# A change to a kernel

A Trainium2 kernel in Tile. Each change is traced through the code before it is run; then its result is given, and at the end why.

## The reference

~~~python
import math
import jax, jax.numpy as jnp
from jax import lax
import numpy as np
D_MODEL = 2048
BATCH = 1
SEQ = 256
DEPTH = 1
LRU_WIDTH = D_MODEL
LRU_HEADS = 16
LRU_HEAD_DIM = LRU_WIDTH // LRU_HEADS
CONV_W = 4
LRU_C = 8.0
HEAD_DIM = 128
N_Q_HEADS = 16
N_KV_HEADS = 4
GQA_GROUP = N_Q_HEADS // N_KV_HEADS
WINDOW = 128
ATTN_WIDTH = N_Q_HEADS * HEAD_DIM
KV_WIDTH = N_KV_HEADS * HEAD_DIM
N_BRANCHES = 2
C_IN = 2 * LRU_WIDTH + ATTN_WIDTH + 2 * KV_WIDTH + N_BRANCHES * D_MODEL
SPLITS = tuple(np.cumsum([LRU_WIDTH, LRU_WIDTH, ATTN_WIDTH, KV_WIDTH, KV_WIDTH]).tolist())
FFN_HIDDEN = int(math.ceil(8 * D_MODEL / 3 / 256) * 256)
N_MOD = 6
EPS = 1e-6
kernel_name = "hybrid_rglru_swa_sink_adaln_block"
def rms_norm(x, g):
    xf = x.astype(jnp.float32)
    inv = lax.rsqrt(jnp.mean(xf * xf, axis=-1, keepdims=True) + EPS)
    return (xf * inv).astype(x.dtype) * g
def modulate(h, shift, scale):
    return h * (1 + scale) + shift
def causal_depthwise_conv(u, w, b):
    S = u.shape[1]
    up = jnp.pad(u, ((0, 0), (CONV_W - 1, 0), (0, 0)))
    out = b
    for k in range(CONV_W):
        out = out + up[:, k:k + S, :] * w[k]
    return out
def rg_lru(u, wa, ba, wx, bx, lam):
    B, S, C = u.shape
    uh = u.reshape(B, S, LRU_HEADS, LRU_HEAD_DIM)
    r = jax.nn.sigmoid(jnp.einsum('bshi,hij->bshj', uh, wa).reshape(B, S, C) + ba)
    i = jax.nn.sigmoid(jnp.einsum('bshi,hij->bshj', uh, wx).reshape(B, S, C) + bx)
    log_a = -LRU_C * r.astype(jnp.float32) * jax.nn.softplus(-lam.astype(jnp.float32))
    a = jnp.exp(log_a)
    beta = jnp.sqrt(-jnp.expm1(2.0 * log_a))
    inp = beta * (i * u).astype(jnp.float32)
    def combine(left, right):
        a1, b1 = left
        a2, b2 = right
        return a1 * a2, a2 * b1 + b2
    _, h = lax.associative_scan(combine, (a, inp), axis=1)
    return h.astype(u.dtype)
def sliding_window_attention(q, k, v, sinks):
    B, S = q.shape[0], q.shape[1]
    nb = S // WINDOW
    qb = q.reshape(B, nb, WINDOW, N_KV_HEADS, GQA_GROUP, HEAD_DIM)
    kb = k.reshape(B, nb, WINDOW, N_KV_HEADS, HEAD_DIM)
    vb = v.reshape(B, nb, WINDOW, N_KV_HEADS, HEAD_DIM)
    pad = ((0, 0), (1, 0), (0, 0), (0, 0), (0, 0))
    kw = jnp.concatenate([jnp.pad(kb, pad)[:, :-1], kb], axis=2)
    vw = jnp.concatenate([jnp.pad(vb, pad)[:, :-1], vb], axis=2)
    s = jnp.einsum('bnqhgd,bnkhd->bnhgqk', qb, kw).astype(jnp.float32) * (HEAD_DIM ** -0.5)
    qi = jnp.arange(WINDOW)[:, None]
    kk = jnp.arange(2 * WINDOW)[None, :]
    band = (kk > qi) & (kk <= qi + WINDOW)
    blk = jnp.arange(nb)[:, None, None]
    valid = band[None] & (blk * WINDOW + kk[None] - WINDOW >= 0)
    s = jnp.where(valid[None, :, None, None], s, -jnp.inf)
    sink = sinks.astype(jnp.float32).reshape(N_KV_HEADS, GQA_GROUP)[None, None, :, :, None, None]
    m = jnp.maximum(jnp.max(s, axis=-1, keepdims=True), sink)
    p = jnp.exp(s - m)
    denom = jnp.sum(p, axis=-1, keepdims=True) + jnp.exp(sink - m)
    p = (p / denom).astype(v.dtype)
    o = jnp.einsum('bnhgqk,bnkhd->bnqhgd', p, vw)
    return o.reshape(B, S, ATTN_WIDTH)
def setup_inputs(seed: int = 0) -> dict:
    key = jax.random.key(seed)
    ks = jax.random.split(key, 24)
    f32 = jnp.float32
    def nrm(k, shape, scale):
        return jax.random.normal(k, shape, f32) * scale
    a0 = jax.random.uniform(ks[11], (DEPTH, LRU_WIDTH), f32, 0.9, 0.999)
    p0 = a0 ** (1.0 / LRU_C)
    lru_lambda = jnp.log(p0) - jnp.log1p(-p0)
    return {
        "x": nrm(ks[0], (BATCH, SEQ, D_MODEL), 1.0),
        "c": nrm(ks[1], (BATCH, D_MODEL), 1.0),
        "ada_w": nrm(ks[2], (DEPTH, D_MODEL, N_MOD * D_MODEL), D_MODEL ** -0.5),
        "ada_b": nrm(ks[3], (DEPTH, N_MOD * D_MODEL), 0.01),
        "norm1_g": 1.0 + nrm(ks[4], (DEPTH, D_MODEL), 0.02),
        "w_in": nrm(ks[5], (DEPTH, D_MODEL, C_IN), D_MODEL ** -0.5),
        "b_in": nrm(ks[6], (DEPTH, C_IN), 0.01),
        "conv_w": nrm(ks[7], (DEPTH, CONV_W, LRU_WIDTH), CONV_W ** -0.5),
        "conv_b": nrm(ks[8], (DEPTH, LRU_WIDTH), 0.01),
        "lru_wa": nrm(ks[9], (DEPTH, LRU_HEADS, LRU_HEAD_DIM, LRU_HEAD_DIM), LRU_HEAD_DIM ** -0.5),
        "lru_ba": nrm(ks[10], (DEPTH, LRU_WIDTH), 0.01),
        "lru_wx": nrm(ks[12], (DEPTH, LRU_HEADS, LRU_HEAD_DIM, LRU_HEAD_DIM), LRU_HEAD_DIM ** -0.5),
        "lru_bx": nrm(ks[13], (DEPTH, LRU_WIDTH), 0.01),
        "lru_lambda": lru_lambda,
        "sinks": nrm(ks[14], (DEPTH, N_Q_HEADS), 0.5),
        "w_lru_out": nrm(ks[15], (DEPTH, LRU_WIDTH, D_MODEL), LRU_WIDTH ** -0.5),
        "w_attn_out": nrm(ks[16], (DEPTH, ATTN_WIDTH, D_MODEL), ATTN_WIDTH ** -0.5),
        "w_o": nrm(ks[17], (DEPTH, D_MODEL, D_MODEL), D_MODEL ** -0.5),
        "norm2_g": 1.0 + nrm(ks[18], (DEPTH, D_MODEL), 0.02),
        "w_ffn_in": nrm(ks[19], (DEPTH, D_MODEL, 2 * FFN_HIDDEN), D_MODEL ** -0.5),
        "w_ffn_out": nrm(ks[20], (DEPTH, FFN_HIDDEN, D_MODEL), FFN_HIDDEN ** -0.5),
        "final_g": 1.0 + nrm(ks[21], (D_MODEL,), 0.02),
    }
def reference(x, c, ada_w, ada_b, norm1_g, w_in, b_in, conv_w, conv_b, lru_wa, lru_ba,
              lru_wx, lru_bx, lru_lambda, sinks, w_lru_out, w_attn_out, w_o, norm2_g,
              w_ffn_in, w_ffn_out, final_g):
    B, S, _ = x.shape
    c_act = jax.nn.silu(c)
    for l in range(DEPTH):
        mod = (c_act @ ada_w[l] + ada_b[l])[:, None, :]
        sh1, sc1, g1, sh2, sc2, g2 = jnp.split(mod, N_MOD, axis=-1)
        h = modulate(rms_norm(x, norm1_g[l]), sh1, sc1)
        proj = h @ w_in[l] + b_in[l]
        u, lru_gate, q, k, v, mix_gates = jnp.split(proj, SPLITS, axis=-1)
        u = causal_depthwise_conv(u, conv_w[l], conv_b[l])
        y_lru = rg_lru(u, lru_wa[l], lru_ba[l], lru_wx[l], lru_bx[l], lru_lambda[l])
        y_lru = y_lru * jax.nn.gelu(lru_gate, approximate=True)
        y_attn = sliding_window_attention(
            q.reshape(B, S, N_Q_HEADS, HEAD_DIM),
            k.reshape(B, S, N_KV_HEADS, HEAD_DIM),
            v.reshape(B, S, N_KV_HEADS, HEAD_DIM),
            sinks[l])
        gate_lru, gate_attn = jnp.split(jax.nn.sigmoid(mix_gates), N_BRANCHES, axis=-1)
        merged = gate_lru * (y_lru @ w_lru_out[l]) + gate_attn * (y_attn @ w_attn_out[l])
        x = x + g1 * (merged @ w_o[l])
        h2 = modulate(rms_norm(x, norm2_g[l]), sh2, sc2)
        gate, up = jnp.split(h2 @ w_ffn_in[l], 2, axis=-1)
        x = x + g2 * ((jax.nn.silu(gate) * up) @ w_ffn_out[l])
    return rms_norm(x, final_g)
_drawn_inputs = setup_inputs
def setup_inputs(seed=0):
    import zlib
    import numpy as np
    out = dict(_drawn_inputs(seed))
    spreads = {}
    factors = {'ada_b': 2.782,
     'norm1_g': 4.259,
     'b_in': 4.816,
     'conv_b': 5.821,
     'lru_ba': 40.35,
     'lru_bx': 27.97,
     'sinks': 7.97,
     'norm2_g': 4.583,
     'final_g': 7.701}
    for name, (base, spread) in spreads.items():
        noise = np.random.default_rng([zlib.crc32(name.encode()), seed]).standard_normal(out[name].shape)
        drawn = base * np.exp(spread * noise) if base else spread * noise
        out[name] = __import__('jax').numpy.asarray(drawn.astype(out[name].dtype))
    for name, factor in factors.items():
        out[name] = (out[name] * factor).astype(out[name].dtype)
    return out
~~~

## The kernel

This version passes the check below. Parts that the changes do not touch are left out, as marked.

~~~python
import math
from contextlib import ExitStack
import concourse.bass as bass
import concourse.tile as tile
from concourse import mybir
from concourse.masks import make_identity
from concourse._compat import with_exitstack
F32 = mybir.dt.float32
F32R = mybir.dt.float32r
AF = mybir.ActivationFunctionType
ALU = mybir.AluOpType
AX = mybir.AxisListType
PSUM = bass.MemoryType.PSUM
P = 128
D = 2048
S = 256
NK = D // P
HID = 5632
NH = HID // P
EPS = 1e-6
NEG = -1.0e30
QK = 128 ** -0.5
CH = 1024
V_C, V_N1, V_N2 = 0, 16, 32
V_BIN = 48
V_CW = V_BIN + 88
V_CB = V_CW + 64
V_BA, V_BX, V_LAM = V_CB + 16, V_CB + 32, V_CB + 48
V_ADA = V_CB + 64
V_SINK = V_ADA + 96
NV = V_SINK + 16
SL_U, SL_LG, SL_Q, SL_K, SL_V, SL_GL, SL_GA = 0, 4, 8, 12, 13, 14, 18
ADA_T = (0, 1, 2, 3, 4)
PIECES = ((0, 3), (3, 7), (7, 11), (11, 16))
AHEAD, N_HI, N_LO, N_ADA, N_B4 = 6, 4, 3, 2, 23
SLACK = 1.5
T_PE, T_DVE, T_ACT, T_DMA = 2.62 / 1024, 1.13 / 1024, 0.95 / 1024, 1.46 / 1024
@with_exitstack
def hybrid_layer(
    ctx: ExitStack, tc, vecs, x_t, c_row, ada_t, ada_g, w_in, bv_row, lru_w, w_lru, w_att, w_o,
    w_f1, w_f2a, w_f2b, w_f2c, fg_row, out,
):
    nc = tc.nc
    ctx.enter_context(tc.manual_schedule())
    const = ctx.enter_context(tc.tile_pool(name="const", bufs=1))
    wp = ctx.enter_context(tc.tile_pool(name="wp", bufs=1))
    hp = ctx.enter_context(tc.tile_pool(name="hp", bufs=2))
    bp = ctx.enter_context(tc.tile_pool(name="bp", bufs=N_B4))
    ap_ = ctx.enter_context(tc.tile_pool(name="ap", bufs=1))
    sp = ctx.enter_context(tc.tile_pool(name="sp", bufs=2))
    ps_w = ctx.enter_context(tc.tile_pool(name="ps_w", bufs=4, space=PSUM))
    ps_m = ctx.enter_context(tc.tile_pool(name="ps_m", bufs=4, space=PSUM))
    dp = ctx.enter_context(tc.tile_pool(name="dp", bufs=1, space=bass.MemoryType.DRAM))
    used = {"b4": 0, "m": 0}
    room = {"b4": N_B4 - 1, "m": 4}
    def free(b4=0, m=0):
        used["b4"] -= b4
        used["m"] -= m
    def b4(name, dt=F32, shape=(4, S)):
        used["b4"] += 1
        return bp.tile([P, *shape], dt, tag="b4", name=name)
    def wtile(name):
        return ps_w.tile([P, 2, S], F32, tag="w", name=name)
    def mtile(name):
        used["m"] += 1
        return ps_m.tile([P, 512], F32, tag="m", name=name)
    def f32(ap):
        return ap.bitcast(F32)
    def rows(t):
        return slice(t * P, (t + 1) * P)
    c_ = [b4(f"c{i}", F32, (CH,)) for i in range(2)]
    for i in range(2):
        nc.sync.dma_start(c_[i][0:1, :], c_row[:, i * CH:(i + 1) * CH])
    vec = const.tile([P, NV], F32, name="vec")
    nc.sync.dma_start(vec, vecs)
    def load_x(name):
        ts = []
        for q in range(4):
            t = b4(f"{name}{q}")
            nc.sync.dma_start(t, x_t[:, 4 * q:4 * q + 4, :])
            ts.append(t)
        return ts
    xT = load_x("xT")
    ones = const.tile([P, P], F32, name="ones")
    nc.vector.memset(ones, 1.0)
    cact = const.tile([P, NK], F32, name="cact")
    nc.scalar.activation(cact, vec[:, V_C:V_C + NK], AF.Silu)
    crow = ap_.tile([P, D], F32, tag="pal", name="crow")
    for i in range(4):
        ps = mtile(f"c_ps{i}")
        nc.tensor.matmul(
            ps, lhsT=ones[0:1, :], rhs=c_[i // 2][0:1, (i % 2) * 512:(i % 2 + 1) * 512], start=True, stop=True
        )
        nc.scalar.activation(crow[:, i * 512:(i + 1) * 512], ps, AF.Silu)
    free(b4=2, m=4)
    ident = const.tile([P, P], F32, name="ident")
    make_identity(nc, ident)
    mask = const.tile([P, 256], F32, name="mask")
    nc.vector.memset(mask, 0.0)
    nc.gpsimd.affine_select(
        out=mask[:, 0:P], in_=mask[:, 0:P], compare_op=ALU.is_gt, fill=NEG, base=0,
# ... lines 102 to 107 left out
    eps_t = const.tile([P, 1], F32, name="eps_t")
    nc.vector.memset(eps_t, EPS)
    clock = {"pe": 0.0, "dve": 0.0, "act": 0.0, "dma": 0.0}
    def charge(dve=0.0, act=0.0):
        clock["dve"] = max(clock["dve"], clock["pe"]) + dve
        clock["act"] = max(clock["act"], clock["pe"]) + act
    def load_time(cols):
        clock["dma"] = max(clock["dma"], clock["pe"]) + cols * T_DMA
        return clock["dma"] + 2
    posts = []
    sides = []
    def run_posts():
        for g in list(posts):
            try:
                charge(*next(g))
            except StopIteration:
                posts.remove(g)
    class Side:
        def __init__(self, gen, most=1):
            self.gen, self.most = gen, most
            self.cost = next(gen)
        def fits(self):
            c = self.cost
            return all(n == 0 or used[k] + n <= room[k] for k, n in zip(("b4", "m"), c[2:4])) and (len(c) < 5 or c[4]())
        def advance(self, force=False):
            if self.cost is None or not (force or self.fits()):
                return False
            charge(*self.cost[:2])
            self.cost = next(self.gen, None)
            return True
        def finish(self):
            while self.cost is not None:
                if not self.advance():
                    clock["pe"] += 1
    def run_sides(end):
        for s in sides:
            for _ in range(s.most):
                if s.cost is None:
                    break
                if max(clock["dve"], clock["pe"]) + s.cost[0] > end + SLACK:
                    if s.fits():
                        return
                    break
                if max(clock["act"], clock["pe"]) + s.cost[1] > end + SLACK or not s.advance():
                    break
    items = []
    live = {}
    at = {"load": 0, "hi": 0, "lo": 0}
    def do_load(i):
        src, cols = items[i][0], items[i][1]
        raw = wp.tile([P, CH], F32, tag="raw", name=f"raw{i}", bufs=AHEAD - 1)
        nc.sync.dma_start(raw[:, :cols], src)
        live[i] = [raw, None, None, load_time(cols)]
    def do_hi(i):
        cols, keep = items[i][1], items[i][4]
        if keep:
            hi = b4(f"hi{i}", F32R, (CH,))
        else:
            hi = wp.tile([P, CH], F32R, tag="hi", name=f"hi{i}", bufs=N_HI)
        nc.scalar.copy(hi[:, :cols], live[i][0][:, :cols])
        clock["act"] = max(clock["act"], live[i][3])
        charge(0, cols * T_ACT)
        live[i][1], live[i][3] = hi, clock["act"]
    def do_lo(i):
        cols, keep = items[i][1], items[i][4]
        if keep:
            lo = b4(f"lo{i}", F32R, (CH,))
        else:
            lo = wp.tile([P, CH], F32R, tag="lo", name=f"lo{i}", bufs=N_LO)
        raw, hi = live[i][0], live[i][1]
        nc.vector.tensor_tensor(lo[:, :cols], raw[:, :cols], f32(hi[:, :cols]), op=ALU.subtract)
        clock["dve"] = max(clock["dve"], live[i][3])
        charge(cols * T_DVE, 0)
        live[i][2], live[i][3] = lo, clock["dve"]
        live[i][0] = None
    def upto(what, fn, n):
        while at[what] < min(n, len(items)):
            fn(at[what])
            at[what] += 1
    def step(i):
        _, cols, mm, post, _, weight = items[i]
        run_posts()
        upto("load", do_load, i + AHEAD)
        upto("hi", do_hi, i + N_HI)
        upto("lo", do_lo, i + N_LO)
        _, hi, lo, t = live.pop(i)
        clock["pe"] = max(clock["pe"], t)
        end = clock["pe"] + cols * T_PE * weight
        mm(hi, lo)
        run_sides(end)
        clock["pe"] = end
        if post is not None:
            posts.append(post())
    def mm3(ps, l, r, start, stop):
        (lh, ll), (rh, rl) = l, r
        nc.tensor.matmul(ps, lhsT=lh, rhs=rh, start=start, stop=False, skip_group_check=True)
        nc.tensor.matmul(ps, lhsT=lh, rhs=rl, start=False, stop=False, skip_group_check=True)
        nc.tensor.matmul(ps, lhsT=ll, rhs=rh, start=False, stop=stop, skip_group_check=True)
    def add_slab(slab, name, act, k0, k1, post, in_rows=False, before=None):
        banks = []
        def products(a, b):
            def go(hi, lo):
                if a == k0:
                    if before is not None:
                        before()
                    banks.extend(wtile(f"{name}_{k0}_{i}") for i in range(2))
                for kt in range(a, b):
                    first, last = kt == k0, kt == k1 - 1
                    ah, al = act(kt)
                    c0 = (kt - a) * 512
                    if in_rows:
                        w = (hi[:, c0:c0 + 512], lo[:, c0:c0 + 512])
                        for t in range(2):
                            mm3(
                                banks[t].rearrange("p j n -> p (j n)"), (ah[:, rows(t)], al[:, rows(t)]), w, first, last
                            )
                    else:
                        for f in range(4):
                            cs = slice(c0 + f * P, c0 + (f + 1) * P)
                            mm3(
                                banks[f // 2][:, f % 2, :], (hi[:, cs], lo[:, cs]), (ah, al), first and f % 2 == 0, last
                            )
            return go
        for a in range(k0, k1, 2):
            b = min(a + 2, k1)
            items.append((
                slab[:, a * 512:b * 512], (b - a) * 512, products(a, b), (lambda: post(banks)) if b == k1 else None,
                False, 1,
            ))
    modc = const.tile([P, 6, NK], F32, name="modc")
    def ada_cols(todo, first=()):
        got = {}
        def fetch(i):
            if i < len(first):
                raws = first[i]
            elif i < len(todo):
                raw = wp.tile([P, D], F32, tag="araw", name=f"aw{todo[i][0]}_{todo[i][1]}", bufs=N_ADA)
                nc.sync.dma_start(raw, ada_t[ADA_T.index(todo[i][0]), todo[i][1]])
                raws = [raw]
            else:
                return
            got[i] = raws, load_time(D)
        yield 0, 0
        for i in range(N_ADA - 1):
            fetch(i)
        for i, (m, kt) in enumerate(todo):
            yield D * T_DVE + 0.1, 0, 0, 0, lambda: got[i][1] < clock["pe"] + 1.5
            fetch(i + N_ADA - 1)
            raws = got.pop(i)[0]
            v = V_ADA + m * NK + kt
            start, dst = vec[:, v:v + 1], modc[:, m, kt:kt + 1]
            n = D // len(raws)
            for j, r in enumerate(raws):
                nc.vector.tensor_tensor_reduce(
                    out=r, in0=r, in1=crow[:, j * n:(j + 1) * n], op0=ALU.mult, op1=ALU.add, scale=1.0,
                    scalar=start, accum_out=dst,
                )
                start = dst
            if m in (1, 4):
                g = (V_N1 if m == 1 else V_N2) + kt
                nc.vector.scalar_tensor_tensor(dst, dst, 1.0, vec[:, g:g + 1], op0=ALU.add, op1=ALU.mult)
            if m == 0:
                yield from modulated(kt)
    h_hi = hp.tile([P, NK, S], F32R, tag="h", name="h_hi")
    h_lo = hp.tile([P, NK, S], F32R, tag="h", name="h_lo")
    def hact(kt):
        while kt not in h_done:
            if not ada.advance():
                clock["pe"] += 1
        return h_hi[:, kt, :], h_lo[:, kt, :]
    normed = {}
    def x_norm(q, rx):
        nc.vector.tensor_tensor(xT[q], xT[q], rx.unsqueeze(1).broadcast_to([P, 4, S]), op=ALU.mult)
        normed[q] = True
    h_done = set()
    def modulated(kt):
        q = kt // 4
        if q not in normed:
            yield 1.13, 0
            x_norm(q, rx)
        yield 0, 0.9
        tj = sp.tile([P, S], F32, tag="t2", name=f"hx{kt}")
        nc.scalar.activation(
            tj, xT[q][:, kt % 4, :], AF.Identity, bias=modc[:, 0, kt:kt + 1], scale=modc[:, 1, kt:kt + 1],
        )
        nc.scalar.copy(h_hi[:, kt, :], tj)
        yield 0.33, 0
        nc.vector.tensor_tensor(h_lo[:, kt, :], tj, f32(h_hi[:, kt, :]), op=ALU.subtract)
        h_done.add(kt)
        if len(h_done) == NK:
            free(b4=4)
    START = [s + g for g in range(4) for s in (SL_U, SL_LG)] + [SL_K, SL_V] + list(range(SL_Q, SL_Q + 4))
    ready = set()
    acc = {}
    def start_post(i, s):
        def post(banks):
            if i == 0:
                acc[s] = b4(f"acc{s}")
            a = acc[s]
            if i > 0:
                for b in range(2):
                    a2 = a[:, 2 * b:2 * b + 2, :]
                    nc.vector.tensor_tensor(a2, banks[b], a2, op=ALU.add)
                yield 1.2, 0
            elif s == SL_V:
                for b in range(2):
                    nc.vector.tensor_tensor(
                        a[:, 2 * b:2 * b + 2, :], banks[b], bvb.rearrange("p (j n) -> p j n", n=S), op=ALU.add
                    )
                yield 1.2, 0
            else:
                for f in range(4):
                    v = V_BIN + 4 * s + f
                    nc.scalar.activation(a[:, f, :], banks[f // 2][:, f % 2, :], AF.Identity, bias=vec[:, v:v + 1])
                yield 0, 1.6
            if i == 0 and s == SL_V:
                free(b4=1)
            if i == len(PIECES) - 1:
                ready.add(s)
        return post
    def piece_ready(i):
        k0, k1 = PIECES[i]
        def before():
            if i == len(PIECES) - 1:
                sides[:0] = mix
        return before
    for i, (k0, k1) in enumerate(PIECES):
        for s in START:
            add_slab(
                w_in[s], f"wi{s}", hact, k0, k1, start_post(i, s), s == SL_V,
                piece_ready(i) if s == START[0] else None,
            )
    items[1], items[2] = items[2], items[1]
    bcs = {}
    def ada_rows():
        got = []
        def fetch(c):
            if c < NK:
                raw = wp.tile([P, D], F32, tag="araw", name=f"ag{c}", bufs=N_ADA)
                nc.sync.dma_start(raw, ada_g[c])
                got.append((raw, load_time(D)))
        yield 0, 0
        fetch(0)
        pa = ap_.tile([P, D], F32, tag="pal", name="pa")
        for kt in range(NK):
            yield D * T_DVE, 0, 0, 0, lambda: got[kt][1] < clock["pe"] + 1.5
            fetch(kt + 1)
            raw = got[kt][0]
            if kt == 0:
                nc.vector.tensor_scalar(pa, raw, cact[:, 0:1], None, op0=ALU.mult)
            else:
                nc.vector.scalar_tensor_tensor(pa, raw, cact[:, kt:kt + 1], pa, op0=ALU.mult, op1=ALU.add)
        for c in range(4):
            yield 0.6, 0
            b = V_ADA + 5 * NK + 4 * c
            dg = sp.tile([P, 4, P], F32, tag="t2", name=f"dg{c}")
            nc.vector.tensor_tensor(
                dg, ident.unsqueeze(1).broadcast_to([P, 4, P]), vec[:, b:b + 4].unsqueeze(2).broadcast_to([P, 4, P]),
                op=ALU.mult,
            )
            yield 0, 0, 0, 1
            pb = mtile(f"pb{c}")
            cs = slice(c * 512, (c + 1) * 512)
            nc.tensor.matmul(pb, lhsT=ones, rhs=pa[:, cs], start=True, stop=False)
            nc.tensor.matmul(pb, lhsT=ones, rhs=dg.rearrange("p j n -> p (j n)"), start=False, stop=True)
            yield 0, 0.55
            nc.scalar.copy(pa[:, cs], pb)
            free(m=1)
        bcs[5] = pa
    nsp = const.tile([P, NK], F32, name="nsp")
    psp = const.tile([P, NK], F32, name="psp")
    def decay(_):
        lam = vec[:, V_LAM:V_LAM + NK]
        e_ = sp.tile([P, NK], F32, tag="sm", name="e_")
        z_ = sp.tile([P, NK], F32, tag="sm2", name="z_")
        w_ = sp.tile([P, NK], F32, tag="sm3", name="w_")
# ... lines 384 to 386 left out
        yield 0, 1.5
        nc.scalar.activation(z_, z_, AF.Exp, scale=-1.0)
        yield 1, 0
        nc.vector.tensor_scalar(w_, z_, 2.0, None, op0=ALU.add)
        nc.vector.reciprocal(w_, w_)
        nc.vector.tensor_tensor(z_, z_, w_, op=ALU.mult)
        nc.vector.tensor_tensor(w_, z_, z_, op=ALU.mult)
# ... lines 394 to 407 left out
    def lru(g):
# ... lines 409 to 427 left out
        def sigmoids():
            for ps, dst, i, vb in waiting:
                for j in range(2):
                    h = 4 * g + 2 * i + j
                    nc.scalar.activation(dst[:, 2 * i + j, :], ps[:, j, :], AF.Sigmoid, bias=vec[:, vb + h:vb + h + 1])
            waiting.clear()
            free(m=2)
        for i in range(2):
# ... lines 436 to 438 left out
            for w, dst, vb in ((0, r, V_BA), (1, ig, V_BX)):
                ps = mtile(f"lr{g}{w}{i}").rearrange("p (j n) -> p j n", n=S)
                for j in range(2):
# ... lines 442 to 444 left out
                    )
                waiting.append((ps, dst, i, vb))
        free(b4=1)
        yield 0, 1.4
# ... lines 449 to 470 left out
        free(b4=5)
# ... lines 472 to 476 left out
        free(b4=1)
        y_hi[g], y_lo[g] = yh, yl
    at_hi, at_lo = {}, {}
    def attention(g):
# ... lines 481 to 485 left out
        for blk in range(2):
# ... lines 487 to 509 left out
            mx = sp.tile([P, 4], F32, tag="mx", name=f"mx{g}{blk}")
            nm = sp.tile([P, 4], F32, tag="nm", name=f"nm{g}{blk}")
            den = sp.tile([P, 4], F32, tag="den", name=f"den{g}{blk}")
            es = sp.tile([P, 4], F32, tag="es", name=f"es{g}{blk}")
# ... lines 514 to 535 left out
            for kb in range(blk + 1):
                pT = sp.tile([P, 512], F32, tag="t2", name=f"pT{g}{blk}{kb}")
# ... lines 538 to 551 left out
        free(b4=2)
        at_hi[g], at_lo[g] = oh, ol
    def mixers(todo):
        for f, g in todo:
            yield from f(g)
    gl, ga, m_hi, m_lo = {}, {}, {}, {}
    def gate_post(s, i, to):
        def post(banks):
            dst = b4(f"gate{s}")
            for f in range(4):
                b = V_BIN + 4 * s + f
                nc.scalar.activation(dst[:, f, :], banks[f // 2][:, f % 2, :], AF.Sigmoid, bias=vec[:, b:b + 1])
            to[i] = dst
            yield 0, 1.8
        return post
    def lru_post(s):
        def post(banks):
            if s == 3:
                free(b4=8)
            for i in range(2):
                a2 = gl[s][:, 2 * i:2 * i + 2, :]
                nc.vector.tensor_tensor(a2, banks[i], a2, op=ALU.mult)
            yield 1.2, 0
        return post
# ... lines 576 to 592 left out
    def force(g):
        return any([m.advance() for m in mix])
    def of(his, los, until=None):
        def act(kt):
            g = kt // 4
            while until is not None and g not in los:
                assert until(g), (used, [x.cost for x in mix])
            while until is None and g not in los:
                run_posts()
            return his[kt // 4][:, kt % 4, :], los[kt // 4][:, kt % 4, :]
        return act
# ... lines 604 to 613 left out
    x1d = dp.tile([S, D], F32, name="x1d")
# ... lines 615 to 638 left out
    def x_first():
        ada.finish()
    for s in range(4):
        add_slab(w_o[s], f"wo{s}", mact, 0, NK, o_post(s), before=x_first if s == 3 else None)
    def rows_of(s, t):
        pt = mtile(f"ptx{s}{t}")
        for j in range(4):
            nc.tensor.transpose(pt[:, j * P:(j + 1) * P], x1T[s][:, j, rows(t)], ident)
        return pt
    def rows_out(s, t, pt):
        xr = b4(f"xr{s}{t}", F32, (512,))
        nc.scalar.copy(xr, pt)
        nc.sync.dma_start(x1d[rows(t), s * 512:(s + 1) * 512], xr)
        free(b4=1, m=1)
    h2 = {}
    def second_norm():
# ... lines 655 to 659 left out
        hh = h2["hi"] = hp.tile([P, NK, S], F32R, tag="h", name="h2_hi")
        hl = h2["lo"] = hp.tile([P, NK, S], F32R, tag="h", name="h2_lo")
        ps = mtile("r2_ps")[:, 0:S]
# ... lines 663 to 665 left out
        sq = b4("sq3")
# ... lines 667 to 675 left out
        nc.scalar.activation(r2, ps, AF.Sqrt, bias=eps_t, scale=1.0 / D)
        nc.vector.reciprocal(r2, r2)
        free(m=1)
# ... lines 679 to 682 left out
        def scaled(p):
            for kt in (2 * p, 2 * p + 1):
                xk = x1T[kt // 4][:, kt % 4, :]
                nc.vector.scalar_tensor_tensor(xk, xk, modc[:, 4, kt:kt + 1], r2, op0=ALU.mult, op1=ALU.mult)
        def high(p):
            for kt in (2 * p, 2 * p + 1):
                nc.scalar.activation(
                    hh[:, kt, :], x1T[kt // 4][:, kt % 4, :], AF.Identity, bias=modc[:, 3, kt:kt + 1]
                )
        def low(p):
            for kt in (2 * p, 2 * p + 1):
                nc.vector.scalar_tensor_tensor(
                    hl[:, kt, :], x1T[kt // 4][:, kt % 4, :], modc[:, 3, kt:kt + 1], f32(hh[:, kt, :]),
                    op0=ALU.add, op1=ALU.subtract,
                )
        def rest():
            pts = []
            for p in range(NK // 2):
                if p < 4:
                    rows_out(2 + p // 2, p % 2, rows_of(2 + p // 2, p % 2))
                for stage, ahead in ((low, 1), (scaled, 3), (high, 2)):
                    if p + ahead < NK // 2:
                        stage(p + ahead)
                yield 1.33, 1.4
# ... lines 707 to 716 left out
    def gate_f_post(s):
        def post(banks):
            sg = silu[s] = b4(f"sg{s}")
            for i in range(2):
                nc.scalar.activation(sg[:, 2 * i:2 * i + 2, :], banks[i], AF.Silu)
            yield 0, 1.1
        return post
# ... lines 724 to 743 left out
    def last_first():
        ada_ffn.finish()
        x2 = fin["x2"] = hp.tile([P, 2, D], F32, tag="h", name="x2")
        fin["fg"] = hp.tile([P, D], F32, tag="h", name="fgb")
        fin["ss"] = const.tile([P, 2, 4], F32, name="ss3")
        for n in range(3):
            for t in range(2):
                pool, tag = ((ps_w, "w"), (ps_m, "m"))[n // 2]
                fin[t, n] = pool.tile([P, 512], F32, tag=tag, name=f"pf{t}{n}")
    def fetch_last():
        yield 0, 0
        nc.sync.dma_start(fin["fg"], fg_row.partition_broadcast(P))
        for t in range(2):
            yield 0, 0
            nc.sync.dma_start(fin["x2"][:, t, :], x1d[rows(t), :])
    def out_products(jobs, t2=(0, 1), hold=None, after=None):
        def go(hi, lo):
            if hold is not None:
                hold.extend((hi, lo, j) for j in jobs)
# ... lines 763 to 780 left out
    def residual(t, n):
        x2, ds_ = fin["x2"][:, t, n * 512:(n + 1) * 512], slice(n * 512, (n + 1) * 512)
        y = sp.tile([P, 512], F32, tag="t2", name=f"y{t}{n}")
        nc.vector.tensor_tensor(y, fin[t, n], bcs[5][:, ds_], op=ALU.mult)
        nc.vector.tensor_tensor(x2, y, x2, op=ALU.add)
        yield
        nc.scalar.activation(y, x2, AF.Square, accum_out=fin["ss"][:, t, n:n + 1])
    def first_blocks():
        for n in range(3):
            for t in range(2):
                g = residual(t, n)
                next(g)
                yield 1.2, 0
                next(g, None)
                yield 0, 0.7
        for t in range(2):
            x2 = fin["x2"][:, t, :3 * 512]
            nc.vector.tensor_tensor(x2, x2, fin["fg"][:, :3 * 512], op=ALU.mult)
            yield 1.7, 0
    for kt in range(0, NH, 2):
        for i in range(2):
            items.append((w_f2a[kt + i], CH, out_products([(kt + i, 0, 0), (kt + i, 1, 512)]), None, False, 1))
        items.append((
            w_f2b[kt // 2], CH, out_products([(kt, 2, 0), (kt + 1, 2, 512)]),
            first_blocks if kt == NH - 2 else None, False, 1,
        ))
    N_HOLD = 4
    held = []
    def finish(t):
        for _ in residual(t, 3):
            pass
        st = sp.tile([P, 1], F32, tag="st", name=f"st3{t}")
        nc.vector.tensor_reduce(st, fin["ss"][:, t, :], axis=AX.X, op=ALU.add)
        r = sp.tile([P, 1], F32, tag="r3", name=f"r3{t}")
        nc.scalar.activation(r, st, AF.Sqrt, bias=eps_t, scale=1.0 / D)
        nc.vector.reciprocal(r, r)
        x2, fg, o = fin["x2"][:, t, :], fin["fg"], out[rows(t), :]
        nc.scalar.activation(x2[:, :1024], x2[:, :1024], AF.Copy, scale=r)
        nc.sync.dma_start(o[:, :1024], x2[:, :1024])
        nc.vector.scalar_tensor_tensor(x2[:, 1536:], x2[:, 1536:], r, fg[:, 1536:], op0=ALU.mult, op1=ALU.mult)
        nc.vector.tensor_scalar(x2[:, 1024:1536], x2[:, 1024:1536], r, None, op0=ALU.mult)
        nc.sync.dma_start(o[:, 1024:], x2[:, 1024:])
    def last_rows():
        for hi, lo, j in held:
            out_products([j], (1,))(hi, lo)
    for kt in range(0, NH, 2):
        late = kt >= NH - 2 * N_HOLD
        items.append((
            w_f2c[kt // 2], CH,
            out_products(
                [(kt, 3, 0), (kt + 1, 3, 512)], (0,) if late else (0, 1), held if late else None,
                last_rows if kt == NH - 2 else None,
            ),
            None, late, 0.5 if late else 1,
        ))
    todo = iter([(decay, 0)] + [(f, g) for f in (lru, attention) for g in range(4)])
    mix = [Side(mixers(todo)) for _ in range(2)]
    ada_ffn = Side(ada_rows())
    cols = [(m, kt) for kt in range(NK) for m in (1, 0)] + [(m, kt) for m in (2, 4, 3) for kt in range(NK)]
    first = []
    for i in range(4):
        parts = []
        for j in range(2):
            n = 2 * i + j
            r = wp.tile([P, CH], F32, tag="raw", name=f"af{n}", bufs=AHEAD - 1) if n < 5 else b4(f"af{n}", F32, (CH,))
            nc.sync.dma_start(r, ada_t[ADA_T.index(cols[i][0]), cols[i][1], :, j * CH:(j + 1) * CH])
            parts.append(r)
        first.append(parts)
    upto("load", do_load, AHEAD - 1)
    ada = Side(ada_cols(cols, first), 2)
    sides.append(ada)
    sqx = []
    for q in range(4):
        sq = b4(f"sqx{q}")
        nc.scalar.activation(sq, xT[q], AF.Square)
        sqx.append(sq)
    rx_ps = mtile("rx_ps")[:, 0:S]
    for kt in range(NK):
        nc.tensor.matmul(rx_ps, lhsT=ones, rhs=sqx[kt // 4][:, kt % 4, :], start=kt == 0, stop=kt == NK - 1)
    rx = const.tile([P, S], F32, name="rx")
    nc.scalar.activation(rx, rx_ps, AF.Sqrt, bias=eps_t, scale=1.0 / D)
    free(b4=7, m=1)
    ada.advance(True)
    ada.advance(True)
    nc.vector.reciprocal(rx, rx)
    x_norm(0, rx)
    while 0 not in h_done:
        ada.advance(True)
    upto("hi", do_hi, N_HI - 1)
    while 1 not in h_done:
        ada.advance(True)
    bvb = b4("bvb", F32, (512,))
    nc.sync.dma_start(bvb, bv_row.partition_broadcast(P))
    clock.update(pe=0.0, dve=0.0, act=0.0, dma=0.0)
    for i in range(len(items)):
        step(i)
    finish(0)
    finish(1)
def _layout(i):
    import numpy as np
    f = lambda n: np.asarray(i[n])
    col = lambda v: v.reshape(-1, P).T
    def slabs(w):
        n = w.shape[1] // 512
        return w.reshape(NK, P, n, 512).transpose(2, 1, 0, 3).reshape(n, P, NK * 512)
    def pairs(w):
        return w.reshape(NH // 2, 2, P, 512).transpose(0, 2, 1, 3).reshape(NH // 2, P, CH)
    ada_w, ada_b = f("ada_w")[0], f("ada_b")[0]
    vecs = np.concatenate(
        [col(f("c")[0]), col(f("norm1_g")[0]), col(f("norm2_g")[0]), col(f("b_in")[0])]
        + [col(f("conv_w")[0, k]) for k in range(4)]
        + [col(f("conv_b")[0]), col(f("lru_ba")[0]), col(f("lru_bx")[0]), col(f("lru_lambda")[0]), col(ada_b)]
        + [np.broadcast_to(f("sinks")[0], (P, 16))],
        axis=1,
    )
    a_t = np.stack([ada_w[:, m * D:(m + 1) * D].T.reshape(NK, P, D) for m in ADA_T])
    lru = np.stack([f("lru_wa")[0], f("lru_wx")[0]]).reshape(2, 4, 4, P, P).transpose(1, 3, 0, 2, 4)
    w2 = f("w_ffn_out")[0]
    made = {
        "vecs": vecs, "x_t": f("x")[0].T.reshape(NK, P, S).transpose(1, 0, 2), "c_row": f("c"), "ada_t": a_t, "ada_g": ada_w[:, 5 * D:].reshape(NK, P, D),
        "w_in": slabs(f("w_in")[0]), "bv_row": f("b_in")[0, 6656:7168], "lru_w": lru,
        "w_lru": slabs(f("w_lru_out")[0]), "w_att": slabs(f("w_attn_out")[0]), "w_o": slabs(f("w_o")[0]),
        "w_f1": slabs(f("w_ffn_in")[0]), "w_f2a": w2[:, :CH].reshape(NH, P, CH),
        "w_f2b": pairs(w2[:, CH:CH + 512]), "w_f2c": pairs(w2[:, CH + 512:]),
        "fg_row": f("final_g"),
    }
    return {k: np.ascontiguousarray(v) for k, v in made.items()}
def kernel(**inputs):
    import concourse.bacc as _bacc
    from concourse.bass_utils import run_bass_kernel_spmd as _run
    nc = _bacc.Bacc("TRN2", target_bir_lowering=False, num_devices=1)
    arrays, args = {}, []
    for name, a in _layout(inputs).items():
        arrays[f"in_{name}_dram"] = a
        args.append(
            nc.dram_tensor(f"in_{name}_dram", a.shape, mybir.dt.from_np(a.dtype), kind="ExternalInput").ap()
        )
    args.append(nc.dram_tensor("out_dram", (S, D), F32, kind="ExternalOutput").ap())
    with tile.TileContext(nc) as tc:
        hybrid_layer(tc, *args)
    r = _run(nc, [arrays], core_ids=[0])
    return r.results[0]["out_dram"].reshape(1, S, D)
~~~

## The check

Each version is built for the chip and then run in the instruction-level simulator with its race detector on. The run must end, and the outputs must be finite and agree with the reference within bounds. A version can fail by a data race, a semaphore race, a deadlock, NaN or inf, wrong values, a read of memory that it has not written, or a refusal by the build. The simulator fills memory that was never written with NaN and refuses most reads of bytes that still belong to an earlier tile. Tile gives a tile its slot at its first write; tiles of one tag take their slots in the order in which the code first writes them, while other ready work may be reordered; a deadlock over slots is found when the kernel is built.

## Change 1, to the kernel above

~~~diff
--- before.py
+++ after.py
@@ -32,12 +32,14 @@
 SL_U, SL_LG, SL_Q, SL_K, SL_V, SL_GL, SL_GA = 0, 4, 8, 12, 13, 14, 18
 ADA_T = (0, 1, 2, 3, 4)
 PIECES = ((0, 3), (3, 7), (7, 11), (11, 16))
-AHEAD, N_HI, N_LO, N_ADA, N_B4 = 6, 4, 3, 2, 23
-SLACK = 1.5
+AHEAD, N_HI, N_LO, N_ADA, N_B4 = 6, 4, 3, 4, 23
+SLACK, LATE = 2.0, 1.5
+N_SPARE, N_WARM = 3, 6
+ADA_K = ((1, 0), (0, 0), (1, 1))
 T_PE, T_DVE, T_ACT, T_DMA = 2.62 / 1024, 1.13 / 1024, 0.95 / 1024, 1.46 / 1024
 @with_exitstack
 def hybrid_layer(
-    ctx: ExitStack, tc, vecs, x_t, c_row, ada_t, ada_g, w_in, bv_row, lru_w, w_lru, w_att, w_o,
+    ctx: ExitStack, tc, vecs, x_t, c_row, ada_k, ada_t, ada_g, w_in, bv_row, lru_w, w_lru, w_att, w_o,
     w_f1, w_f2a, w_f2b, w_f2c, fg_row, out,
 ):
     nc = tc.nc
@@ -83,16 +85,12 @@
     xT = load_x("xT")
     ones = const.tile([P, P], F32, name="ones")
     nc.vector.memset(ones, 1.0)
+    warm = mtile("warm")
+    for _ in range(N_WARM):
+        nc.tensor.matmul(warm[:, 0:P], lhsT=ones, rhs=ones, start=True, stop=True)
+    free(m=1)
     cact = const.tile([P, NK], F32, name="cact")
     nc.scalar.activation(cact, vec[:, V_C:V_C + NK], AF.Silu)
-    crow = ap_.tile([P, D], F32, tag="pal", name="crow")
-    for i in range(4):
-        ps = mtile(f"c_ps{i}")
-        nc.tensor.matmul(
-            ps, lhsT=ones[0:1, :], rhs=c_[i // 2][0:1, (i % 2) * 512:(i % 2 + 1) * 512], start=True, stop=True
-        )
-        nc.scalar.activation(crow[:, i * 512:(i + 1) * 512], ps, AF.Silu)
-    free(b4=2, m=4)
     ident = const.tile([P, P], F32, name="ident")
     make_identity(nc, ident)
     mask = const.tile([P, 256], F32, name="mask")
@@ -135,6 +133,9 @@
             charge(*self.cost[:2])
             self.cost = next(self.gen, None)
             return True
+        def finish_to(self, there):
+            while not there():
+                assert self.advance(True)
         def finish(self):
             while self.cost is not None:
                 if not self.advance():
@@ -235,67 +236,82 @@
                 False, 1,
             ))
     modc = const.tile([P, 6, NK], F32, name="modc")
-    def ada_cols(todo, first=()):
-        got = {}
-        def fetch(i):
-            if i < len(first):
-                raws = first[i]
-            elif i < len(todo):
-                raw = wp.tile([P, D], F32, tag="araw", name=f"aw{todo[i][0]}_{todo[i][1]}", bufs=N_ADA)
-                nc.sync.dma_start(raw, ada_t[ADA_T.index(todo[i][0]), todo[i][1]])
-                raws = [raw]
+    class Halves:
+        def __init__(self, srcs):
+            self.srcs, self.got, self.n, self.own = srcs, [], 0, 0
+            self.spare = lambda: False
+        def fetch(self):
+            while self.n < len(self.srcs):
+                if self.own < N_ADA:
+                    t = wp.tile([P, CH], F32, tag="araw", name=f"aw{self.n}", bufs=N_ADA)
+                    self.own += 1
+                    kind = "own"
+                elif self.spare():
+                    t = b4(f"aw{self.n}", F32, (CH,))
+                    kind = "b4"
+                else:
+                    return
+                nc.sync.dma_start(t, self.srcs[self.n])
+                self.n += 1
+                self.got.append((t, kind, load_time(CH)))
+        def here(self):
+            return bool(self.got) and self.got[0][2] < clock["pe"] + LATE
+        def take(self):
+            t, kind, _ = self.got.pop(0)
+            if kind == "own":
+                self.own -= 1
             else:
-                return
-            got[i] = raws, load_time(D)
+                free(b4=1)
+            return t
+    cols_done = set()
+    def ada_cols(todo, halves):
         yield 0, 0
-        for i in range(N_ADA - 1):
-            fetch(i)
-        for i, (m, kt) in enumerate(todo):
-            yield D * T_DVE + 0.1, 0, 0, 0, lambda: got[i][1] < clock["pe"] + 1.5
-            fetch(i + N_ADA - 1)
-            raws = got.pop(i)[0]
+        for m, kt in todo:
             v = V_ADA + m * NK + kt
             start, dst = vec[:, v:v + 1], modc[:, m, kt:kt + 1]
-            n = D // len(raws)
-            for j, r in enumerate(raws):
+            for j in range(2):
+                if not halves.got:
+                    halves.fetch()
+                yield CH * T_DVE + 0.1, 0, 0, 0, halves.here
+                r = halves.take()
                 nc.vector.tensor_tensor_reduce(
-                    out=r, in0=r, in1=crow[:, j * n:(j + 1) * n], op0=ALU.mult, op1=ALU.add, scale=1.0,
+                    out=r, in0=r, in1=crow[:, j * CH:(j + 1) * CH], op0=ALU.mult, op1=ALU.add, scale=1.0,
                     scalar=start, accum_out=dst,
                 )
                 start = dst
+                halves.fetch()
             if m in (1, 4):
                 g = (V_N1 if m == 1 else V_N2) + kt
                 nc.vector.scalar_tensor_tensor(dst, dst, 1.0, vec[:, g:g + 1], op0=ALU.add, op1=ALU.mult)
-            if m == 0:
-                yield from modulated(kt)
+            cols_done.add((m, kt))
     h_hi = hp.tile([P, NK, S], F32R, tag="h", name="h_hi")
     h_lo = hp.tile([P, NK, S], F32R, tag="h", name="h_lo")
     def hact(kt):
         while kt not in h_done:
-            if not ada.advance():
+            if not hmod.advance() and not ada.advance():
                 clock["pe"] += 1
         return h_hi[:, kt, :], h_lo[:, kt, :]
-    normed = {}
-    def x_norm(q, rx):
+    normed = set()
+    h_done = set()
+    def x_norm(q):
         nc.vector.tensor_tensor(xT[q], xT[q], rx.unsqueeze(1).broadcast_to([P, 4, S]), op=ALU.mult)
-        normed[q] = True
-    h_done = set()
-    def modulated(kt):
-        q = kt // 4
-        if q not in normed:
-            yield 1.13, 0
-            x_norm(q, rx)
-        yield 0, 0.9
-        tj = sp.tile([P, S], F32, tag="t2", name=f"hx{kt}")
-        nc.scalar.activation(
-            tj, xT[q][:, kt % 4, :], AF.Identity, bias=modc[:, 0, kt:kt + 1], scale=modc[:, 1, kt:kt + 1],
-        )
-        nc.scalar.copy(h_hi[:, kt, :], tj)
-        yield 0.33, 0
-        nc.vector.tensor_tensor(h_lo[:, kt, :], tj, f32(h_hi[:, kt, :]), op=ALU.subtract)
-        h_done.add(kt)
-        if len(h_done) == NK:
-            free(b4=4)
+        normed.add(q)
+    def modulated():
+        for kt in range(NK):
+            q = kt // 4
+            if q not in normed:
+                yield 1.13, 0
+                x_norm(q)
+            yield 0, 0.9, 0, 0, lambda: {(0, kt), (1, kt)} <= cols_done
+            tj = sp.tile([P, S], F32, tag="t2", name=f"hx{kt}")
+            nc.scalar.activation(
+                tj, xT[q][:, kt % 4, :], AF.Identity, bias=modc[:, 0, kt:kt + 1], scale=modc[:, 1, kt:kt + 1],
+            )
+            nc.scalar.copy(h_hi[:, kt, :], tj)
+            yield 0.33, 0
+            nc.vector.tensor_tensor(h_lo[:, kt, :], tj, f32(h_hi[:, kt, :]), op=ALU.subtract)
+            h_done.add(kt)
+        free(b4=4)
     START = [s + g for g in range(4) for s in (SL_U, SL_LG)] + [SL_K, SL_V] + list(range(SL_Q, SL_Q + 4))
     ready = set()
     acc = {}
@@ -330,6 +346,7 @@
         def before():
             if i == len(PIECES) - 1:
                 sides[:0] = mix
+                halves.spare = lambda: False
         return before
     for i, (k0, k1) in enumerate(PIECES):
         for s in START:
@@ -340,23 +357,19 @@
     items[1], items[2] = items[2], items[1]
     bcs = {}
     def ada_rows():
-        got = []
-        def fetch(c):
-            if c < NK:
-                raw = wp.tile([P, D], F32, tag="araw", name=f"ag{c}", bufs=N_ADA)
-                nc.sync.dma_start(raw, ada_g[c])
-                got.append((raw, load_time(D)))
+        got = Halves([ada_g[kt, :, j * CH:(j + 1) * CH] for kt in range(NK) for j in range(2)])
         yield 0, 0
-        fetch(0)
+        got.fetch()
         pa = ap_.tile([P, D], F32, tag="pal", name="pa")
         for kt in range(NK):
-            yield D * T_DVE, 0, 0, 0, lambda: got[kt][1] < clock["pe"] + 1.5
-            fetch(kt + 1)
-            raw = got[kt][0]
-            if kt == 0:
-                nc.vector.tensor_scalar(pa, raw, cact[:, 0:1], None, op0=ALU.mult)
-            else:
-                nc.vector.scalar_tensor_tensor(pa, raw, cact[:, kt:kt + 1], pa, op0=ALU.mult, op1=ALU.add)
+            for j in range(2):
+                yield CH * T_DVE, 0, 0, 0, got.here
+                raw, p = got.take(), pa[:, j * CH:(j + 1) * CH]
+                if kt == 0:
+                    nc.vector.tensor_scalar(p, raw, cact[:, 0:1], None, op0=ALU.mult)
+                else:
+                    nc.vector.scalar_tensor_tensor(p, raw, cact[:, kt:kt + 1], p, op0=ALU.mult, op1=ALU.add)
+                got.fetch()
         for c in range(4):
             yield 0.6, 0
             b = V_ADA + 5 * NK + 4 * c
@@ -836,39 +849,75 @@
     todo = iter([(decay, 0)] + [(f, g) for f in (lru, attention) for g in range(4)])
     mix = [Side(mixers(todo)) for _ in range(2)]
     ada_ffn = Side(ada_rows())
-    cols = [(m, kt) for kt in range(NK) for m in (1, 0)] + [(m, kt) for m in (2, 4, 3) for kt in range(NK)]
+    cols = [(m, kt) for kt in range(NK) for m in (1, 0) if (m, kt) not in ADA_K] + [(m, kt) for m in (2, 4, 3) for kt in range(NK)]
+    halves = Halves([
+        ada_t[ADA_T.index(m), kt, :, j * CH:(j + 1) * CH] for m, kt in cols for j in range(2)
+    ])
+    ada = Side(ada_cols(cols, halves), 3)
+    hmod = Side(modulated(), 2)
+    sides.extend((hmod, ada))
     first = []
-    for i in range(4):
+    for n, (m, kt) in enumerate(ADA_K):
         parts = []
         for j in range(2):
-            n = 2 * i + j
-            r = wp.tile([P, CH], F32, tag="raw", name=f"af{n}", bufs=AHEAD - 1) if n < 5 else b4(f"af{n}", F32, (CH,))
-            nc.sync.dma_start(r, ada_t[ADA_T.index(cols[i][0]), cols[i][1], :, j * CH:(j + 1) * CH])
+            r = b4(f"ak{n}{j}", F32, (CH,))
+            nc.sync.dma_start(r, ada_k[n, :, j * CH:(j + 1) * CH])
             parts.append(r)
         first.append(parts)
+        if n == 1:
+            upto("load", do_load, 1)
+    halves.spare = lambda: halves.n < 2
+    halves.fetch()
+    upto("load", do_load, 2)
+    halves.spare = lambda: halves.n < 6
+    halves.fetch()
     upto("load", do_load, AHEAD - 1)
-    ada = Side(ada_cols(cols, first), 2)
-    sides.append(ada)
-    sqx = []
+    rx_ps = mtile("rx_ps")[:, 0:S]
     for q in range(4):
         sq = b4(f"sqx{q}")
         nc.scalar.activation(sq, xT[q], AF.Square)
-        sqx.append(sq)
-    rx_ps = mtile("rx_ps")[:, 0:S]
-    for kt in range(NK):
-        nc.tensor.matmul(rx_ps, lhsT=ones, rhs=sqx[kt // 4][:, kt % 4, :], start=kt == 0, stop=kt == NK - 1)
+        for k in range(4):
+            nc.tensor.matmul(rx_ps, lhsT=ones, rhs=sq[:, k, :], start=q + k == 0, stop=q + k == 6)
     rx = const.tile([P, S], F32, name="rx")
     nc.scalar.activation(rx, rx_ps, AF.Sqrt, bias=eps_t, scale=1.0 / D)
-    free(b4=7, m=1)
-    ada.advance(True)
-    ada.advance(True)
     nc.vector.reciprocal(rx, rx)
-    x_norm(0, rx)
-    while 0 not in h_done:
+    x_norm(0)
+    free(b4=4, m=1)
+    def by_pe(n):
+        m, kt = ADA_K[n]
+        ps = mtile(f"ak_ps{n}")[:, 0:1]
+        for k in range(NK):
+            h, c0 = first[n][k // 8], (k % 8) * P
+            nc.tensor.matmul(ps, lhsT=h[:, c0:c0 + P], rhs=cact[:, k:k + 1], start=k == 0, stop=k == NK - 1)
+        dst, v = modc[:, m, kt:kt + 1], V_ADA + m * NK + kt
+        nc.vector.tensor_tensor(dst, ps, vec[:, v:v + 1], op=ALU.add)
+        if m == 1:
+            nc.vector.scalar_tensor_tensor(dst, dst, 1.0, vec[:, V_N1 + kt:V_N1 + kt + 1], op0=ALU.add, op1=ALU.mult)
+        cols_done.add((m, kt))
+        free(b4=2, m=1)
+    by_pe(0)
+    by_pe(1)
+    upto("hi", do_hi, 1)
+    hmod.finish_to(lambda: 0 in h_done)
+    upto("lo", do_lo, 1)
+    crow = ap_.tile([P, D], F32, tag="pal", name="crow")
+    for i in range(4):
+        ps = mtile(f"c_ps{i}")
+        nc.tensor.matmul(
+            ps, lhsT=ones[0:1, :], rhs=c_[i // 2][0:1, (i % 2) * 512:(i % 2 + 1) * 512], start=True, stop=True
+        )
+        nc.scalar.activation(crow[:, i * 512:(i + 1) * 512], ps, AF.Silu)
+    free(b4=2, m=4)
+    halves.spare = lambda: len(halves.got) - halves.own < N_SPARE
+    while (0, 1) not in cols_done:
         ada.advance(True)
-    upto("hi", do_hi, N_HI - 1)
-    while 1 not in h_done:
+    by_pe(2)
+    hmod.finish_to(lambda: 1 in h_done)
+    upto("hi", do_hi, 2)
+    upto("lo", do_lo, 2)
+    while (0, 2) not in cols_done:
         ada.advance(True)
+    hmod.finish_to(lambda: 2 in h_done)
     bvb = b4("bvb", F32, (512,))
     nc.sync.dma_start(bvb, bv_row.partition_broadcast(P))
     clock.update(pe=0.0, dve=0.0, act=0.0, dma=0.0)
@@ -896,8 +945,13 @@
     a_t = np.stack([ada_w[:, m * D:(m + 1) * D].T.reshape(NK, P, D) for m in ADA_T])
     lru = np.stack([f("lru_wa")[0], f("lru_wx")[0]]).reshape(2, 4, 4, P, P).transpose(1, 3, 0, 2, 4)
     w2 = f("w_ffn_out")[0]
+    a_k = np.stack([
+        ada_w[:, m * D + kt * P:m * D + (kt + 1) * P].reshape(NK, P, P).transpose(1, 0, 2).reshape(P, D)
+        for m, kt in ADA_K
+    ])
     made = {
-        "vecs": vecs, "x_t": f("x")[0].T.reshape(NK, P, S).transpose(1, 0, 2), "c_row": f("c"), "ada_t": a_t, "ada_g": ada_w[:, 5 * D:].reshape(NK, P, D),
+        "vecs": vecs, "x_t": f("x")[0].T.reshape(NK, P, S).transpose(1, 0, 2), "c_row": f("c"), "ada_k": a_k,
+        "ada_t": a_t, "ada_g": ada_w[:, 5 * D:].reshape(NK, P, D),
         "w_in": slabs(f("w_in")[0]), "bv_row": f("b_in")[0, 6656:7168], "lru_w": lru,
         "w_lru": slabs(f("w_lru_out")[0]), "w_att": slabs(f("w_attn_out")[0]), "w_o": slabs(f("w_o")[0]),
         "w_f1": slabs(f("w_ffn_in")[0]), "w_f2a": w2[:, :CH].reshape(NH, P, CH),
~~~

### Trace

1. The diff, hunk by hunk.
 - Constants: `N_ADA` goes 2 to 4, `SLACK` to 2.0; `LATE`, `N_SPARE`, `N_WARM` and `ADA_K` are new; the layer takes `ada_k`.
 - Prologue: six warm-up matmuls into an `m` bank; the `crow` block moves down.
 - `Side.finish_to` is new.
 - `ada_cols` uses a `Halves` class: half columns [128,1024] in tag `araw` or in `b4`. `modulated` becomes its own generator over all 16 kt, driven by side `hmod`; `normed` becomes a set.
 - `piece_ready` turns off spare fetching at the last piece.
 - `ada_rows` works in halves.
 - Startup: `ADA_K` columns are computed on PE by `by_pe`, the `sqx` matmuls are interleaved, and hi 0, lo 0 and lo 1 are emitted earlier.
 - `_layout` builds `a_k`.

2. Does `araw` still fit? Before: 2 slots of 2048 fp32 = 16 KiB. Now 4 slots of 1024 fp32 = 16 KiB. The space is equal. The new const tiles are none; `warm` reuses an `m` bank.

3. Warm-up: `warm[:, 0:P]` is 128 fp32 columns, inside one bank. `ones` is written by `nc.vector.memset(ones, 1.0)` just above. Nothing reads `warm`, so its content does not matter; the slot returns after its last write.

4. Are there enough `b4` slots at startup? c 2, xT 4, `ak` 6 give 12. The first `halves.fetch()` takes n=0..3 as own; at n=4 `halves.n < 2` is false. The second, with `halves.n < 6`, takes n=4 and 5 in `b4`: 14. `sqx` adds 4: 18 of 23. During the first three pieces: acc 14, xT 4, bvb 1, spares at most 3 by `len(halves.got) - halves.own < N_SPARE`: 22. This fits 23.

5. `Halves` bookkeeping. Does `take` release a slot before its reader is emitted? It lowers `own` or frees `b4`, then `tensor_tensor_reduce` is emitted, then `halves.fetch()`. No allocation sits between, so the order in the code is reader first, new tile second. Can `got` be empty at `take`? `if not halves.got: halves.fetch()` runs first; with an empty list `own` is 0, so one half is fetched. Sources and consumers both number two per column. Closed. Leftover spares when `mix` starts hold at most 3 slots; the needs of `lru` and `attention` are partly left out, so no conclusion is drawn there.

6. Raw tiles: 5 slots, loads 0..4 in the prologue. `do_lo(0)` and `do_lo(1)` are emitted there, so step 0's `raw5` takes slot 0 after its readers, and step 1's `raw6` takes slot 1. No cycle.

7. `by_pe` indexing. `a_k[n][p, k*128+j] = ada_w[k*128+p, m*D+kt*128+j]`. For k=0, c0=0 in half 0; k=8 gives half 1, c0=0; k=15 gives half 1, c0=896. `rhs=cact[:, k:k+1]` is silu(c) for rows k*128+p. The output partition is j, matching `modc[:, m, kt]`. The add has one PSUM input and one SBUF input, legal for VectorE. For m=1 the factor `(1+sc)*norm1_g` is applied. `cols` drops the three `ADA_K` entries, so no column is done twice. Argument order: `ada_k` follows `c_row` in both the signature and `made`. Correct.

8. `rx_ps`: `start=q + k == 0` holds only for q=0, k=0; `stop=q + k == 6` only for q=3, k=3. Sixteen matmuls in one group, as the accumulation rules need. The ACT read comes after. Correct.

9. `crow`: written now after `hmod.finish_to(lambda: 0 in h_done)`, but before the first `ada.advance(True)`. Does `ada`'s construction touch it? `next(gen)` stops at `yield 0, 0`, so no. Closed.

10. Same question for `hmod`: how far does its construction run? `Side.__init__` does `self.cost = next(gen)`. In `modulated`, kt=0, q=0, `normed` is empty at that point, so `if q not in normed:` is true and the generator suspends at `yield 1.13, 0`, inside the branch. `hmod = Side(modulated(), 2)` stands above the `sqx` loop.

11. What happens next on that branch? After `reciprocal(rx, rx)` the prologue calls `x_norm(0)`: `xT[0]` becomes `x*rx`, and 0 joins `normed`. Then `hmod.finish_to(lambda: 0 in h_done)` calls `advance(True)`, whose `next(self.gen)` resumes after the yield and runs `x_norm(q)` with q=0. The test is already behind it, and `x_norm` itself has no guard. So `xT[0]` becomes `x*rx*rx`.

12. Did the earlier form do this? There `modulated(kt)` was entered by `yield from` only after the m=0 column was reduced, later than `x_norm(0, rx)`, so the test saw q=0 present. The new eager start is what breaks it. For kt=4, 8 and 12 the branch is reached once each and `normed` gains q only there, so q=1..3 are scaled once.

13. Size of the fault. Channels 0..511 of h carry one extra factor rx per token. x is standard normal over 2048 channels, so mean of squares deviates by about sqrt(2/2048) = 3.1 % and rx from 1 by about 1.6 %. A quarter of the contraction is affected, giving about 0.8 % in every projection. `norm1_g` is about 4.26, so q and k are large, and scores with a standard deviation in the tens move by some tenths before the exponential. The values stay finite. The kernel's three-product hi/lo matmuls aim at near fp32 accuracy, which suggests bounds far below a percent, though the bounds themselves are not printed.

14. Ordering of the second `x_norm(0)`: both are VectorE writes to `xT[0]` under Tile's tracked dependencies, and the ACT read of kt=0 follows. No race, only a wrong number. `ada_rows`: `pa` halves at kt=0 are both written by `tensor_scalar` before any accumulation; correct.

15. Weighing. Slots, banks, indices and ordering close in the printed lines. The one certain fault, on every schedule, is the double scaling of `xT[0]` through the generator suspended past its test. It yields finite outputs off by roughly a percent or more through the softmax. The forecast is wrong values; the remaining chance of a pass lies in bounds loose enough to swallow it.

Verdict before the run: it gives wrong values (chance of passing: 10 in 100).

### Result

The version gave wrong values.

~~~text
output 0 (1, 256, 2048): relative error 3.007e-02 (under 2e-2 is asked for); farthest at (0, 78, 254): -7.77091121673584 for -4.036756992340088
~~~

## Trying a fix

Steps 10 and 11 found this fault. The relative error 3.007e-02 against 2e-2, finite at (0, 78, 254), fits xT[0] scaled twice by rx. Constructing hmod after x_norm(0) lets its first test see q=0 in normed and keeps the early scaling.

~~~diff
--- before.py
+++ after.py
@@ -855,6 +855,4 @@
     ])
     ada = Side(ada_cols(cols, halves), 3)
-    hmod = Side(modulated(), 2)
-    sides.extend((hmod, ada))
     first = []
     for n, (m, kt) in enumerate(ADA_K):
@@ -883,4 +881,6 @@
     nc.vector.reciprocal(rx, rx)
     x_norm(0)
+    hmod = Side(modulated(), 2)
+    sides.extend((hmod, ada))
     free(b4=4, m=1)
     def by_pe(n):
~~~

The generator now starts with 0 in normed, skips the branch and suspends at its column test, so each xT[q] is scaled once. Nothing uses hmod or sides before that point, and construction writes no tile, so slot order and the b4 and m counts are unchanged. A second numerical fault could hide under the 3 percent error, but column indices, PSUM groups and the half-column accounting recount correctly, so a pass is likely. Chance of passing: 92 in 100.

The patched version passed the check.

The run confirms that the patched version agrees with the reference within bounds; it was not run on a chip. This cures the fault: each group of `xT` is scaled once, and the column test of `modulated` is kept. It gives up no part of the change, since only the place where `hmod` is built moves. The pass shows that no second fault large enough to break the bound was hidden.

## Why change 1 failed

A generator does not repeat a test that it has passed. The rule comes from the code: `self.cost = next(gen)` runs the body up to its first `yield`, so state that is tested before that `yield` must be settled before the `Side` is built, or be tested again after the `yield`. In the first kernel `yield from modulated(kt)` was entered only after the m = 0 column, so the test came after `x_norm(0, rx)`. A chip would be harmed too, because the extra multiply is in the instruction stream.

The trace in hindsight. The forecast of wrong values was right. Steps 10 and 11 decided it. Step 12's account of the first kernel holds, since two advances there reach only column (1, 0) before `x_norm(0, rx)`. Recounted and true: 12, 14, 18 and 22 slots of `b4`, 16 KiB for `araw`, c0 = 896 at k = 15, stop at q = k = 3.

Step 13 is false in "bounds far below a percent": the check asks for under 2e-2. Its 0.8 % per projection stands as arithmetic (1.56 % times the root of one quarter); the guess about the bound does not, and the output error was about 3 %. Step 4 covers only startup and the first three pieces; step 5 rightly left the later slots to unprinted lines. Step 5 is wrong on one count: with an empty list the loop in `fetch` takes up to `N_ADA` halves into `araw`, and more into `b4` while `spare` allows, not one, which leaves its conclusion standing. The result settles step 15's doubt whether the bounds would swallow the fault, and the patched version's pass shows that the second scaling alone took the output past the bound.

To carry over. When a change moves guarded work into a generator that is primed at construction, check which tests `next` has already passed at priming, and whether other code does the same work before the generator resumes.
